# A change to a kernel

A Trainium2 kernel in raw Bass for eight cores. Each change is traced through the code before it is run; then its result is given, and at the end why.

## The inputs

From the reference program:

~~~python
D_MODEL = 1024
BATCH = 1
SEQ = 2048
DEPTH = 1
CHUNK = 64
N_MIXERS = 4
EXPAND = 2
D_INNER = EXPAND * D_MODEL
EPS = 1e-6
CONV_K = 31
FOX_HEAD_DIM = 128
FOX_HEADS = D_INNER // FOX_HEAD_DIM
QUERY_BLOCK = 128
GLA_HEADS = 4
GLA_KEY_DIM = D_INNER // 2
GLA_DK = GLA_KEY_DIM // GLA_HEADS
GLA_DV = D_INNER // GLA_HEADS
GLA_GATE_RANK = 16
GLA_GATE_NORM = 16.0
LRU_CONV_K = 4
LRU_BLOCKS = 16
LRU_BLOCK_W = D_INNER // LRU_BLOCKS
LRU_C = 8.0
kernel_name = "hybrid_interleaved_conv_fox_gla_rglru"
_drawn_inputs = setup_inputs
def setup_inputs(seed: int = 0) -> dict:
    key = jax.random.key(seed)
    ks = iter(jax.random.split(key, 40))
    f32 = jnp.float32
    def nrm(shape, scale):
        return jax.random.normal(next(ks), shape, f32) * scale
    def gain(shape):
        return 1.0 + nrm(shape, 0.01)
    n0, n1, n2, n3 = _count(0), _count(1), _count(2), _count(3)
    E, D = D_INNER, D_MODEL
    a0 = jax.random.uniform(next(ks), (n3, E), f32, 0.9, 0.999)
    s = a0 ** (1.0 / LRU_C)
    lam = jnp.log(s) - jnp.log1p(-s)
    return {
        "x": nrm((BATCH, SEQ, D), 1.0),
        "norm_g": gain((DEPTH, D)),
        "final_g": gain((D,)),
        "conv_w_in": nrm((n0, D, 3 * E), D ** -0.5),
        "conv_w_dw": nrm((n0, CONV_K, E), CONV_K ** -0.5),
        "conv_b_dw": nrm((n0, E), 0.02),
        "conv_ln_g": gain((n0, E)),
        "conv_ln_b": nrm((n0, E), 0.02),
        "conv_w_out": nrm((n0, E, D), E ** -0.5),
        "fox_w_in": nrm((n1, D, 4 * E + FOX_HEADS), D ** -0.5),
        "fox_b_f": 2.0 + nrm((n1, FOX_HEADS), 0.5),
        "fox_w_out": nrm((n1, E, D), E ** -0.5),
        "gla_w_in": nrm((n2, D, 2 * GLA_KEY_DIM + 2 * E), D ** -0.5),
        "gla_w_g1": nrm((n2, D, GLA_GATE_RANK), D ** -0.5),
        "gla_w_g2": nrm((n2, GLA_GATE_RANK, GLA_KEY_DIM), GLA_GATE_RANK ** -0.5),
        "gla_b_g": nrm((n2, GLA_KEY_DIM), 0.02),
        "gla_gn_g": gain((n2, GLA_DV)),
        "gla_w_out": nrm((n2, E, D), E ** -0.5),
        "lru_w_in": nrm((n3, D, 2 * E), D ** -0.5),
        "lru_w_conv": nrm((n3, LRU_CONV_K, E), LRU_CONV_K ** -0.5),
        "lru_b_conv": nrm((n3, E), 0.02),
        "lru_w_a": nrm((n3, LRU_BLOCKS, LRU_BLOCK_W, LRU_BLOCK_W), LRU_BLOCK_W ** -0.5),
        "lru_b_a": nrm((n3, E), 0.02),
        "lru_w_x": nrm((n3, LRU_BLOCKS, LRU_BLOCK_W, LRU_BLOCK_W), LRU_BLOCK_W ** -0.5),
        "lru_b_x": nrm((n3, E), 0.02),
        "lru_lam": lam,
        "lru_w_out": nrm((n3, E, D), E ** -0.5),
    }
def setup_inputs(seed=0):
    import zlib
    import numpy as np
    out = dict(_drawn_inputs(seed))
    spreads = {}
    factors = {'norm_g': 24.663,
     'final_g': 200.0,
     'conv_b_dw': 46.43,
     'conv_ln_g': 200.0,
     'conv_ln_b': 129.333}
    for name, (base, spread) in spreads.items():
        noise = np.random.default_rng([zlib.crc32(name.encode()), seed]).standard_normal(out[name].shape)
        drawn = base * np.exp(spread * noise) if base else spread * noise
        out[name] = __import__('jax').numpy.asarray(drawn.astype(out[name].dtype))
    for name, factor in factors.items():
        out[name] = (out[name] * factor).astype(out[name].dtype)
    return out
~~~

## The kernel

This version passes the check below.

~~~python
from contextlib import ExitStack
import concourse.bass as bass
from concourse import mybir
CORES = 8
P = 128
SEQ = 2048
D = 1024
E = 2048
TAPS = 31
EPS = 1e-6
BLOCKS = E // P
PAIRS = BLOCKS // 2
KD = D // P
TOK = SEQ // CORES
TILES = TOK // P
PAD = 32
T = PAD + TOK
FIRST = PAD - (TAPS - 1)
X_PIECES = 4
KX = KD // X_PIECES
XC = 96
X_COLS = T // XC
BANK = 512
PART_A, PART_B, PART_G = 0, 1, 2
GATES_AFTER_PAIR = (0, 1, 1, 1, 1, 1, 1, 1)
FULL_CHUNKS = (0,)
FULL_GATES = tuple(range(6, 16))
ACT_TAPS = 8
DVE_TAPS = TAPS - ACT_TAPS
ADDS = ACT_TAPS // 2
ACT_STEP, DVE_STEP = 3.9, 3.5
LOOK = 5
RAW, SPLIT, PROD, PACC, SQ, UBANKS = 6, 7, 4, 6, 4, 4
DVE_LO = tuple(range(5))
SHIFT_PAIRS = 2
CENTER_PAIRS = 3
MERGE_AT = 8
Y_GROUPS = [(0, 1), (1, 2)] + [(c, c + 2) for c in range(2, BLOCKS, 2)]
LAST_K = 4
def chunk_order():
    order, gates = [], iter(range(BLOCKS))
    for p in range(PAIRS):
        for blk in (2 * p, 2 * p + 1):
            order += [(PART_B, blk), (PART_A, blk)]
        order += [(PART_G, next(gates)) for _ in range(GATES_AFTER_PAIR[p])]
    return order + [(PART_G, blk) for blk in gates]
ORDER = chunk_order()
N_IN = len(ORDER)
N_ALL = N_IN + BLOCKS
AT = {chunk: i for i, chunk in enumerate(ORDER)}
FULL = [i < N_IN and (i in FULL_CHUNKS or ORDER[i][0] == PART_G and ORDER[i][1] in FULL_GATES) for i in range(N_ALL)]
RAW_GATES = sum(GATES_AFTER_PAIR[:PAIRS - 1])
def nth_split(i):
    return i - sum(FULL[:i])
SPLIT_CHUNKS = [i for i in range(N_ALL) if not FULL[i]]
EARLY = SPLIT_CHUNKS[nth_split(N_IN) + SPLIT - 1] + 1
def lo_on_dve(i):
    return i in DVE_LO
def nth_lo(i):
    return sum(lo_on_dve(j) == lo_on_dve(i) for j in SPLIT_CHUNKS if j < i)
def lo_slot_use(i):
    n = nth_split(i)
    return sum(not lo_on_dve(j) and (nth_split(j) - n) % SPLIT == 0 for j in SPLIT_CHUNKS if j < i) + 1
TAP, MERGE, CENTER = "tap", "merge", "center"
def conv_order():
    order = []
    for p in range(PAIRS):
        for n in range(2 * DVE_TAPS):
            order.append((TAP, p, n // 2, n % 2))
            if p and n == MERGE_AT:
                order += [(MERGE, p - 1, 0, side) for side in range(2)]
            if p == CENTER_PAIRS and n > MERGE_AT and (n - MERGE_AT) % 3 == 0 and (n - MERGE_AT) // 3 <= CENTER_PAIRS:
                order.append((CENTER, (n - MERGE_AT) // 3 - 1, 0, 0))
    return order + [(MERGE, PAIRS - 1, 0, side) for side in range(2)]
CONV = conv_order()
CONV_AT = {step: n for n, step in enumerate(CONV)}
def paced(count, budget, ready, fixed, cost):
    done, until, left = 0, [], 0.0
    for step in range(N_IN):
        left = min(left, 0.0) + budget - fixed(step)
        while done < count and left > 0 and ready(done) <= step:
            done, left = done + 1, left - cost
        until.append(done)
    return until
def split_next(step):
    return not FULL[step + LOOK] and lo_on_dve(step + LOOK)
ACT_UNTIL = paced(2 * ACT_TAPS * PAIRS, ACT_STEP, lambda n: AT[PART_A, 2 * (n // (2 * ACT_TAPS)) + 1] + 2,
                  lambda i: 1.90 * (not FULL[i + LOOK]) + 0.28 * (ORDER[i][0] != PART_A), 0.41)
def adds_ready(products):
    done = 0
    while done < 2 * ADDS * PAIRS:
        p, j, side = done // (2 * ADDS), done % (2 * ADDS) // 2 + 1, done % 2
        if 2 * ACT_TAPS * p + 4 * min(j, ADDS - 1) + 2 * side + 2 > products:
            break
        done += 1
    return done
def dve_ready(n):
    what, p, _, _ = CONV[n]
    if what == MERGE:
        return next((i + 2 for i in range(N_IN) if ACT_UNTIL[i] >= 2 * ACT_TAPS * (p + 1)), N_IN)
    return AT[PART_A, 2 * p + 1] + 1
DVE_UNTIL = paced(len(CONV), DVE_STEP, dve_ready,
                  lambda i: 1.14 * split_next(i) + 0.37 * (ORDER[i][0] == PART_A), 0.40)
def step_of(n):
    return next((i for i in range(N_IN) if DVE_UNTIL[i] > n), N_IN)
def centered_at(p):
    return CONV_AT[(CENTER, p, 0, 0) if p < CENTER_PAIRS else (MERGE, p, 0, 1)]
SHIFT_STEP = step_of(CONV_AT[MERGE, SHIFT_PAIRS - 1, 0, 1]) + 1
SQUARE_STEP = [max(step_of(centered_at(p)) + 1, step_of(centered_at(0)) + 1 + p) for p in range(PAIRS)]
SUM_STEP = [step + 1 for step in SQUARE_STEP]
assert SHIFT_STEP + 2 <= step_of(CONV_AT[TAP, CENTER_PAIRS, 0, 0]) < N_IN
def conv_block_kernel(nc, xT, x_rows, ident_in, vec_in, w_dw, final_g, w_in, w_out, out):
    f32, f32r = mybir.dt.float32, mybir.dt.float32r
    ALU, ACT = mybir.AluOpType, mybir.ActivationFunctionType
    ctx = ExitStack()
    with ctx:
        base = 16512
        used = [base]
        def place(name, cols, dtype, at=None):
            if at is None:
                at = used[0]
                used[0] = at + 4 * cols
            return nc.alloc_sbuf_tensor_at(name, [P, cols], dtype, offset=at)
        act_at = used[0]
        x_sb = place("x_sb", KD * T, f32)
        h = place("h", KD * T, f32)
        h_hi = place("h_hi", KD * T, f32r)
        h_lo = place("h_lo", KD * T, f32r)
        w_raw = place("w_raw", RAW * D, f32)
        w_hi = place("w_hi", SPLIT * D, f32r)
        w_lo = place("w_lo", SPLIT * D, f32r)
        v_at = used[0]
        v = place("v", BLOCKS * T, f32)
        sig = place("sig", 2 * T, f32)
        prod_at = used[0]
        prod = place("prod", PROD * 2 * TOK, f32)
        pacc = place("pacc", PACC * 2 * TOK, f32)
        c_at = used[0]
        conv = place("conv", BLOCKS * TOK, f32)
        gate = place("gate", BLOCKS * TOK, f32)
        ident = place("ident", P, f32)
        wdw = place("wdw", BLOCKS * TAPS, f32)
        vec = place("vec", 3 * BLOCKS + KD, f32)
        ones = place("ones", P, f32)
        ones_e = place("ones_e", P, f32)
        ones_s = place("ones_s", P, f32)
        shift = place("shift", TOK, f32)
        msq = place("msq", TOK, f32)
        diag = place("diag", X_COLS * XC, f32)
        stat = place("stat", 64, f32)
        assert used[0] <= 229344, used[0]
        x_sq = place("x_sq", KD * T, f32, c_at)
        x_sum = place("x_sum", T, f32, prod_at)
        y_hi = place("y_hi", BLOCKS * TOK, f32r, act_at)
        y_lo = place("y_lo", BLOCKS * TOK, f32r, act_at + 4 * BLOCKS * TOK)
        rows = place("rows", TILES * D, f32, v_at)
        fin_g = place("fin_g", D, f32, v_at + 4 * TILES * D)
        sq = place("sq", SQ * 2 * TOK, f32)
        var_bc = place("var_bc", TOK, f32)
        assert used[0] <= 229344, used[0]
        bdw, lng, lnb, nrm = vec[:, 0:16], vec[:, 16:32], vec[:, 32:48], vec[:, 48:56]
        half4, x_eps, x_r = stat[:, 0:4], stat[0:XC, 4:4 + X_COLS], stat[0:XC, 8:8 + X_COLS]
        v_var, v_eps, v_r = stat[:, 24:24 + TILES], stat[:, 12:12 + TILES], stat[:, 14:14 + TILES]
        row_ss, row_eps, row_r = stat[:, 16:20], stat[:, 20:22], stat[:, 22:24]
        u = [ctx.enter_context(nc.psum_tensor(f"u{n}", [P, BANK], f32)) for n in range(UBANKS)]
        acc = [ctx.enter_context(nc.psum_tensor(f"acc{n}", [P, BANK], f32)) for n in range(2)]
        bc_ps = ctx.enter_context(nc.psum_tensor("bc_ps", [P, BANK], f32))
        col_ps = ctx.enter_context(nc.psum_tensor("col_ps", [P, BANK], f32))
        def part(t, n, size):
            return t[:, n * size:(n + 1) * size]
        def hk(t, k, lo=FIRST):
            return t[:, k * T + lo:(k + 1) * T]
        def stationary(t, i, k):
            at = (nth_split(i) % SPLIT) * D + k * P
            return t[:, at:at + P]
        def tap(c, k):
            return v[:, c * T + FIRST + k:c * T + FIRST + k + TOK]
        def weight(c, k):
            return wdw[:, c * TAPS + k:c * TAPS + k + 1]
        def blocks_in(t, g):
            lo, hi = Y_GROUPS[g]
            return t[:, lo * TOK:hi * TOK]
        def blocks_of(t):
            return t.rearrange("p (c t) -> p c t", t=TOK)
        def over(ps, n):
            return ps.unsqueeze(1).broadcast_to([P, n, TOK])
        def sem(name):
            return ctx.enter_context(nc.semaphore(name))
        vec_in_sem, ident_loaded, wdw_in, fin_in = sem("vec_in"), sem("ident_in"), sem("wdw_in"), sem("fin_in")
        x_in = [sem(f"x_in{n}") for n in range(X_PIECES)]
        w_in_sem = [sem(f"w_in{n}") for n in range(RAW)]
        rows_in, rows_out = [sem(f"rows_in{n}") for n in range(TILES)], sem("rows_out")
        const_set, x_squared, x_added, x_col = sem("const_set"), sem("x_squared"), sem("x_added"), sem("x_col")
        x_eps_set, x_rstd, x_diag, x_bc = sem("x_eps_set"), sem("x_rstd"), sem("x_diag"), sem("x_bc")
        x_gained, h_set, h_hi_set, h_lo_set = sem("x_gained"), sem("h_set"), sem("h_hi_set"), sem("h_lo_set")
        hi_set, neg_set, lo_set, mm_done = sem("hi_set"), sem("neg_set"), sem("lo_set"), sem("mm_done")
        lo_added = [sem(f"lo_added{n}") for n in range(SPLIT)]
        sig_ready, v_ready, gate_ready, raw_silu = sem("sig_ready"), sem("v_ready"), sem("gate_ready"), sem("raw_silu")
        prod_ready, pool_added, tap_done = sem("prod_ready"), sem("pool_added"), sem("tap_done")
        conv_done, shift_bc, shift_set, centered = sem("conv_done"), sem("shift_bc"), sem("shift_set"), sem("centered")
        squared, square_used, mean_sq = sem("squared"), sem("square_used"), sem("mean_sq")
        var_set, var_col = sem("var_set"), sem("var_col")
        v_eps_set, v_rstd, v_diag, v_bc = sem("v_eps_set"), sem("v_rstd"), sem("v_diag"), sem("v_bc")
        mean_off, scaled, swished, gated = sem("mean_off"), sem("scaled"), sem("swished"), sem("gated")
        y_hi_set, y_lo_set, out_done = sem("y_hi_set"), sem("y_lo_set"), sem("out_done")
        fin_scaled, summed, row_sq = sem("fin_scaled"), sem("summed"), sem("row_sq")
        row_eps_set, row_rstd, row_done = sem("row_eps_set"), sem("row_rstd"), sem("row_done")
        def wait_loaded(eng, i):
            eng.wait_ge(w_in_sem[i % RAW], 16 * (i // RAW + 1))
        def wait_lo(eng, i):
            if lo_on_dve(i):
                eng.wait_ge(lo_set, nth_lo(i) + 1)
            else:
                eng.wait_ge(lo_added[nth_split(i) % SPLIT], 16 * lo_slot_use(i))
        def wait_used(eng, i):
            eng.wait_ge(mm_done, i + 1)
        def wait_drained(eng, i):
            kind, blk = ORDER[i]
            eng.wait_ge({PART_A: v_ready, PART_B: sig_ready, PART_G: gate_ready}[kind], blk + 1)
        def free_split_slot(eng, i):
            n = nth_split(i)
            if n >= SPLIT:
                wait_used(eng, SPLIT_CHUNKS[n - SPLIT])
        def adds_through(p, j, side):
            return 2 * ADDS * p + 2 * (j - 1) + side + 1
        def taps_through(p, j, side):
            return 2 * DVE_TAPS * p + 2 * j + side + 1
        def wait_centered(eng, p):
            if p < CENTER_PAIRS:
                eng.wait_ge(centered, p + 1)
            else:
                eng.wait_ge(conv_done, 2 * p + 2)
        def source(i):
            if i < N_IN:
                kind, blk = ORDER[i]
                return w_in[kind * BLOCKS + blk]
            return w_out[i - N_IN]
        def wait_raw_free(eng, i):
            if FULL[i]:
                wait_used(eng, i)
            elif lo_on_dve(i):
                eng.wait_ge(lo_set, nth_lo(i) + 1)
            else:
                eng.wait_ge(neg_set, nth_lo(i) + 1)
        block = ctx.enter_context(nc.Block())
        @block.sync
        def _(sp):
            def load_w(i):
                if i >= RAW:
                    wait_raw_free(sp, i - RAW)
                sp.dma_start(part(w_raw, i % RAW, D), source(i)).then_inc(w_in_sem[i % RAW], 16)
            sp.dma_start(vec[:, :], vec_in).then_inc(vec_in_sem, 16)
            for n in range(X_PIECES):
                sp.dma_start(part(x_sb, n, KX * T), xT[n]).then_inc(x_in[n], 16)
            load_w(0)
            sp.dma_start(ident[:, :], ident_in).then_inc(ident_loaded, 16)
            load_w(1)
            sp.dma_start(wdw[:, :], w_dw).then_inc(wdw_in, 16)
            for i in range(2, N_ALL - LAST_K):
                load_w(i)
            sp.wait_ge(conv_done, BLOCKS)
            sp.dma_start(fin_g[:, :], final_g.partition_broadcast(P)).then_inc(fin_in, 16)
            for t in range(TILES):
                sp.dma_start(part(rows, t, D), x_rows[t * P:(t + 1) * P, :]).then_inc(rows_in[t], 16)
            for i in range(N_ALL - LAST_K, N_ALL):
                load_w(i)
            for t in range(TILES):
                for b in range(2):
                    sp.wait_ge(row_done, 2 * t + b + 1)
                    sp.dma_start(out[t * P:(t + 1) * P, b * BANK:(b + 1) * BANK],
                                 part(rows, 2 * t + b, BANK)).then_inc(rows_out, 16)
            sp.wait_ge(rows_out, 2 * TILES * 16)
        @block.scalar
        def _(act):
            def make_hi(i):
                if FULL[i]:
                    return
                wait_loaded(act, i)
                free_split_slot(act, i)
                nc.scalar.activation(part(w_hi, nth_split(i) % SPLIT, D), part(w_raw, i % RAW, D), ACT.Copy)\
                  .then_inc(hi_set, 1)
                if not lo_on_dve(i):
                    nc.scalar.activation(part(w_lo, nth_split(i) % SPLIT, D), part(w_raw, i % RAW, D), ACT.Copy,
                                         scale=-1.0).then_inc(neg_set, 1)
            def drain(i):
                kind, blk = ORDER[i]
                if kind == PART_A:
                    return
                act.wait_ge(mm_done, i + 1)
                if kind == PART_B:
                    if blk >= 2:
                        act.wait_ge(v_ready, blk - 1)
                    nc.scalar.activation(part(sig, blk % 2, T)[:, FIRST:T], u[i % UBANKS][:, FIRST:T], ACT.Sigmoid)\
                      .then_inc(sig_ready, 1)
                else:
                    nc.scalar.activation(part(gate, blk, TOK), u[i % UBANKS][:, 0:TOK],
                                         ACT.Copy if blk < RAW_GATES else ACT.Silu).then_inc(gate_ready, 1)
            def products(lo, hi):
                for r in range(lo, hi):
                    p, n = r // (2 * ACT_TAPS), r % (2 * ACT_TAPS)
                    j, s, side = n // 4, n % 4 // 2, n % 2
                    c, k = 2 * p + s, 2 * j + side
                    if k == 0:
                        act.wait_ge(v_ready, c + 1)
                        if c >= PACC:
                            act.wait_ge(conv_done, c - PACC + 1)
                    if j == 0:
                        dst = part(pacc, c % PACC, 2 * TOK)
                    else:
                        fill = 2 * (ADDS - 1) * p + 2 * (j - 1) + s
                        if side == 0 and fill >= PROD:
                            p0, n0 = (fill - PROD) // (2 * (ADDS - 1)), (fill - PROD) % (2 * (ADDS - 1))
                            act.wait_ge(pool_added, adds_through(p0, n0 // 2 + 1, n0 % 2))
                        dst = part(prod, fill % PROD, 2 * TOK)
                    dst = dst[:, side * TOK:(side + 1) * TOK]
                    if k == 0:
                        nc.scalar.activation(dst, tap(c, k), ACT.Identity, scale=weight(c, k), bias=bdw[:, c:c + 1])\
                          .then_inc(prod_ready, 1)
                    else:
                        nc.scalar.activation(dst, tap(c, k), ACT.Copy, scale=weight(c, k)).then_inc(prod_ready, 1)
            def square(p):
                wait_centered(act, p)
                if p >= SQ:
                    act.wait_ge(square_used, p - SQ + 1)
                nc.scalar.activation(part(sq, p % SQ, 2 * TOK), part(conv, p, 2 * TOK), ACT.Square).then_inc(squared, 1)
            for n in range(X_PIECES):
                act.wait_ge(x_in[n], 16)
                nc.scalar.activation(part(x_sq, n, KX * T), part(x_sb, n, KX * T), ACT.Square).then_inc(x_squared, 1)
            for i in range(LOOK - 1):
                make_hi(i)
            for n in range(X_PIECES):
                act.wait_ge(h_set, n + 1)
                nc.scalar.activation(part(h_hi, n, KX * T), part(h, n, KX * T), ACT.Copy).then_inc(h_hi_set, 1)
            make_hi(LOOK - 1)
            act.wait_ge(wdw_in, 16)
            for i in range(N_IN):
                if i:
                    drain(i - 1)
                make_hi(i + LOOK)
                products(ACT_UNTIL[i - 1] if i else 0, ACT_UNTIL[i])
                if i == SHIFT_STEP + 1:
                    act.wait_ge(shift_bc, 1)
                    nc.scalar.activation(shift[:, :], bc_ps[:, 0:TOK], ACT.Copy).then_inc(shift_set, 1)
                for p in range(PAIRS):
                    if SQUARE_STEP[p] == i:
                        square(p)
            drain(N_IN - 1)
            products(ACT_UNTIL[N_IN - 1], 2 * ACT_TAPS * PAIRS)
            for p in range(PAIRS - 1):
                if SQUARE_STEP[p] >= N_IN:
                    square(p)
            for i in range(N_IN + LOOK, EARLY):
                make_hi(i)
            act.wait_ge(gate_ready, RAW_GATES)
            nc.scalar.activation(gate[:, 0:RAW_GATES * TOK], gate[:, 0:RAW_GATES * TOK], ACT.Silu).then_inc(raw_silu, 1)
            square(PAIRS - 1)
            act.wait_ge(square_used, PAIRS)
            nc.scalar.activation(msq[:, :], bc_ps[:, 0:TOK], ACT.Square).then_inc(mean_sq, 1)
            def swish(g):
                act.wait_ge(scaled, g + 1)
                for c in range(*Y_GROUPS[g]):
                    nc.scalar.activation(part(conv, c, TOK), part(conv, c, TOK), ACT.Silu,
                                         scale=lng[:, c:c + 1], bias=lnb[:, c:c + 1]).then_inc(swished, 1)
            def split_y(g):
                act.wait_ge(gated, g + 1)
                if g == 0:
                    wait_used(act, N_IN - 1)
                nc.scalar.activation(blocks_in(y_hi, g), blocks_in(conv, g), ACT.Copy).then_inc(y_hi_set, 1)
            swish(0)
            for g in range(len(Y_GROUPS)):
                if g + 1 < len(Y_GROUPS):
                    swish(g + 1)
                split_y(g)
                if g >= 2 and EARLY + g - 2 < N_ALL:
                    make_hi(EARLY + g - 2)
            for i in range(EARLY + len(Y_GROUPS) - 2, N_ALL):
                make_hi(i)
            for t in range(TILES):
                for b in range(2):
                    act.wait_ge(summed, 2 * t + b + 1)
                    nc.scalar.activation(u[2 * t + b][:, :], part(rows, 2 * t + b, BANK), ACT.Square,
                                         accum_out=row_ss[:, 2 * t + b:2 * t + b + 1]).then_inc(row_sq, 1)
        @block.vector
        def _(dve):
            def make_lo(i):
                if FULL[i] or not lo_on_dve(i):
                    return
                dve.wait_ge(hi_set, nth_split(i) + 1)
                slot = nth_split(i) % SPLIT
                nc.vector.tensor_tensor(part(w_lo, slot, D), part(w_raw, i % RAW, D),
                                        part(w_hi, slot, D).bitcast(f32), ALU.subtract).then_inc(lo_set, 1)
            def glu(i):
                kind, blk = ORDER[i]
                if kind != PART_A:
                    return
                dve.wait_ge(mm_done, i + 1)
                dve.wait_ge(sig_ready, blk + 1)
                nc.vector.tensor_tensor(part(v, blk, T)[:, FIRST:T], u[i % UBANKS][:, FIRST:T],
                                        part(sig, blk % 2, T)[:, FIRST:T], ALU.mult).then_inc(v_ready, 1)
            def conv_steps(lo, hi):
                for what, p, j, side in CONV[lo:hi]:
                    c = 2 * p + side
                    if what == TAP:
                        conv_tap(p, j, side, c)
                    elif what == MERGE:
                        dve.wait_ge(pool_added, adds_through(p, ADDS, side))
                        dve.wait_ge(tap_done, taps_through(p, DVE_TAPS - 1, side))
                        nc.vector.tensor_tensor(part(conv, c, TOK), part(conv, c, TOK),
                                                part(pacc, c % PACC, 2 * TOK)[:, 0:TOK], ALU.add).then_inc(conv_done, 1)
                    else:
                        dve.wait_ge(shift_set, 1)
                        dve.wait_ge(conv_done, 2 * p + 2)
                        piece = blocks_of(part(conv, p, 2 * TOK))
                        nc.vector.tensor_tensor(piece, piece, over(shift[:, :], 2), ALU.subtract).then_inc(centered, 1)
            def conv_tap(p, j, side, c):
                a, k = acc[side][:, 0:TOK], ACT_TAPS + j
                if j:
                    dve.wait_ge(tap_done, taps_through(p, j - 1, side))
                else:
                    dve.wait_ge(v_ready, c + 1)
                    if p:
                        dve.wait_ge(tap_done, taps_through(p - 1, DVE_TAPS - 1, side))
                if j == 0 and p < CENTER_PAIRS:
                    nc.vector.tensor_scalar(a, tap(c, k), weight(c, k), None, op0=ALU.mult).then_inc(tap_done, 1)
                elif j == 0:
                    dve.wait_ge(shift_set, 1)
                    nc.vector.scalar_tensor_tensor(out=a, in0=tap(c, k), scalar=weight(c, k), in1=shift[:, :],
                                                   op0=ALU.mult, op1=ALU.subtract).then_inc(tap_done, 1)
                else:
                    nc.vector.scalar_tensor_tensor(out=a if j < DVE_TAPS - 1 else part(conv, c, TOK), in0=tap(c, k),
                                                   scalar=weight(c, k), in1=a, op0=ALU.mult, op1=ALU.add)\
                      .then_inc(tap_done, 1)
            nc.vector.memset(half4, -0.5).then_inc(const_set, 1)
            nc.vector.memset(ones[:, :], 1.0).then_inc(const_set, 1)
            nc.vector.memset(ones_e[:, :], 1.0 / E).then_inc(const_set, 1)
            nc.vector.memset(ones_s[:, :], 1.0 / (2 * P * SHIFT_PAIRS)).then_inc(const_set, 1)
            for n in range(1, X_PIECES):
                dve.wait_ge(x_squared, n + 1)
                if n > 1:
                    dve.wait_ge(x_added, n - 1)
                nc.vector.tensor_tensor(part(x_sq, 0, KX * T), part(x_sq, 0, KX * T), part(x_sq, n, KX * T), ALU.add)\
                  .then_inc(x_added, 1)
            dve.wait_ge(x_added, X_PIECES - 1)
            nc.vector.tensor_tensor(x_sum[:, :], x_sq[:, 0:T], x_sq[:, T:2 * T], ALU.add).then_inc(x_added, 1)
            dve.wait_ge(x_col, 1)
            nc.vector.tensor_scalar(x_eps, col_ps[0:XC, 0:X_COLS], 1.0 / D, EPS, op0=ALU.mult, op1=ALU.add)\
              .then_inc(x_eps_set, 1)
            dve.wait_ge(ident_loaded, 16)
            dve.wait_ge(x_rstd, 1)
            for n in range(X_COLS):
                nc.vector.tensor_scalar(diag[0:XC, n * XC:(n + 1) * XC], ident[0:XC, 0:XC], x_r[:, n:n + 1], None,
                                        op0=ALU.mult).then_inc(x_diag, 1)
            make_lo(0)
            make_lo(1)
            dve.wait_ge(x_bc, 1)
            for n in range(X_PIECES + 1):
                if n < X_PIECES:
                    dve.wait_ge(x_gained, KX * (n + 1))
                    piece = part(h, n, KX * T).rearrange("p (k t) -> p k t", t=T)
                    nc.vector.tensor_tensor(piece, piece, bc_ps[:, 0:T].unsqueeze(1).broadcast_to([P, KX, T]), ALU.mult)\
                      .then_inc(h_set, 1)
                if n:
                    dve.wait_ge(h_hi_set, n)
                    nc.vector.tensor_tensor(part(h_lo, n - 1, KX * T), part(h, n - 1, KX * T),
                                            part(h_hi, n - 1, KX * T).bitcast(f32), ALU.subtract).then_inc(h_lo_set, 1)
            for i in range(2, LOOK):
                make_lo(i)
            dve.wait_ge(wdw_in, 16)
            for i in range(N_IN):
                if i:
                    glu(i - 1)
                make_lo(i + LOOK)
                conv_steps(DVE_UNTIL[i - 1] if i else 0, DVE_UNTIL[i])
            conv_steps(DVE_UNTIL[N_IN - 1], len(CONV))
            dve.wait_ge(mean_sq, 1)
            nc.vector.tensor_tensor(var_bc[:, :], col_ps[:, 0:TOK], msq[:, :], ALU.subtract).then_inc(var_set, 1)
            dve.wait_ge(var_set, 1)
            for t in range(TILES):
                nc.vector.scalar_tensor_tensor(out=diag[:, t * P:(t + 1) * P], in0=var_bc[:, t * P:(t + 1) * P], scalar=1.0,
                                               in1=ident[:, :], op0=ALU.mult, op1=ALU.mult,
                                               accum_out=v_var[:, t:t + 1]).then_inc(var_col, 1)
            dve.wait_ge(var_col, TILES)
            nc.vector.tensor_scalar(v_eps, v_var, EPS, None, op0=ALU.add).then_inc(v_eps_set, 1)
            dve.wait_ge(v_rstd, 1)
            for t in range(TILES):
                nc.vector.tensor_scalar(diag[:, t * P:(t + 1) * P], ident[:, :], v_r[:, t:t + 1], None, op0=ALU.mult)\
                  .then_inc(v_diag, 1)
            def take_mean_off(g):
                piece, n = blocks_of(blocks_in(conv, g)), Y_GROUPS[g][1] - Y_GROUPS[g][0]
                nc.vector.tensor_tensor(piece, piece, over(bc_ps[:, 0:TOK], n), ALU.subtract).then_inc(mean_off, 1)
            def scale(g):
                piece, n = blocks_of(blocks_in(conv, g)), Y_GROUPS[g][1] - Y_GROUPS[g][0]
                dve.wait_ge(mean_off, g + 1)
                nc.vector.tensor_tensor(piece, piece, over(col_ps[:, 0:TOK], n), ALU.mult).then_inc(scaled, 1)
            def apply_gate(g):
                hi = Y_GROUPS[g][1]
                dve.wait_ge(swished, hi)
                dve.wait_ge(raw_silu, 1)
                dve.wait_ge(gate_ready, max(hi, RAW_GATES))
                nc.vector.tensor_tensor(blocks_in(conv, g), blocks_in(conv, g), blocks_in(gate, g), ALU.mult)\
                  .then_inc(gated, 1)
            def split_y(g):
                dve.wait_ge(y_hi_set, g + 1)
                nc.vector.tensor_tensor(blocks_in(y_lo, g), blocks_in(conv, g), blocks_in(y_hi, g).bitcast(f32),
                                        ALU.subtract).then_inc(y_lo_set, 1)
            for g in range(4):
                take_mean_off(g)
            dve.wait_ge(v_bc, 1)
            scale(0)
            scale(1)
            for g in range(len(Y_GROUPS)):
                apply_gate(g)
                if g + 2 < len(Y_GROUPS):
                    if g + 4 < len(Y_GROUPS):
                        take_mean_off(g + 4)
                    scale(g + 2)
                split_y(g)
            dve.wait_ge(fin_in, 16)
            nc.vector.tensor_scalar(fin_g[:, :], fin_g[:, :], float(D) ** 0.5, None, op0=ALU.mult).then_inc(fin_scaled, 1)
            for t in range(TILES):
                dve.wait_ge(rows_in[t], 16)
                for b in range(2):
                    dve.wait_ge(out_done, 2 * t + b + 1)
                    nc.vector.tensor_tensor(part(rows, 2 * t + b, BANK), u[2 * t + b][:, :], part(rows, 2 * t + b, BANK),
                                            ALU.add).then_inc(summed, 1)
                dve.wait_ge(row_sq, 2 * t + 2)
                nc.vector.tensor_scalar(row_eps[:, t:t + 1], row_ss[:, 2 * t:2 * t + 1], row_ss[:, 2 * t + 1:2 * t + 2],
                                        float(D) * EPS, op0=ALU.add, op1=ALU.add).then_inc(row_eps_set, 1)
                dve.wait_ge(row_rstd, t + 1)
                dve.wait_ge(fin_scaled, 1)
                for b in range(2):
                    half = part(rows, 2 * t + b, BANK)
                    nc.vector.scalar_tensor_tensor(out=half, in0=half, scalar=row_r[:, t:t + 1],
                                                   in1=part(fin_g, b, BANK), op0=ALU.mult, op1=ALU.mult)\
                      .then_inc(row_done, 1)
        @block.gpsimd
        def _(pool):
            pool.wait_ge(vec_in_sem, 16)
            for k in range(KD):
                if k % KX == 0:
                    pool.wait_ge(x_in[k // KX], 16)
                nc.gpsimd.tensor_scalar(part(h, k, T), part(x_sb, k, T), nrm[:, k:k + 1], 1.0,
                                        op0=ALU.mult, op1=ALU.mult).then_inc(x_gained, 1)
            pool.wait_ge(const_set, 1)
            pool.wait_ge(x_eps_set, 1)
            nc.gpsimd.tensor_tensor(x_r, x_eps, half4[0:XC, 0:X_COLS], ALU.pow).then_inc(x_rstd, 1)
            def add_lo(i):
                if FULL[i] or lo_on_dve(i):
                    return
                pool.wait_ge(neg_set, nth_lo(i) + 1)
                slot = nth_split(i) % SPLIT
                pool.dma_start(part(w_lo, slot, D), source(i), accum_op=ALU.add).then_inc(lo_added[slot], 16)
            def add_products(lo, hi):
                for n in range(lo, hi):
                    p, j, side = n // (2 * ADDS), n % (2 * ADDS) // 2 + 1, n % 2
                    total = part(pacc, (2 * p + side) % PACC, 2 * TOK)
                    if j < ADDS:
                        pool.wait_ge(prod_ready, 2 * ACT_TAPS * p + 4 * j + 2 * side + 2)
                        if j > 1:
                            pool.wait_ge(pool_added, adds_through(p, j - 1, side))
                        fill = 2 * (ADDS - 1) * p + 2 * (j - 1) + side
                        nc.gpsimd.tensor_tensor(total, total, part(prod, fill % PROD, 2 * TOK), ALU.add)\
                          .then_inc(pool_added, 1)
                    else:
                        pool.wait_ge(pool_added, adds_through(p, ADDS - 1, side))
                        nc.gpsimd.tensor_tensor(total[:, 0:TOK], total[:, 0:TOK], total[:, TOK:2 * TOK], ALU.add)\
                          .then_inc(pool_added, 1)
            for i in range(DVE_LO[-1] + 1, LOOK):
                add_lo(i)
            for i in range(N_IN):
                add_lo(i + LOOK)
                add_products(adds_ready(ACT_UNTIL[i - 1]) if i else 0, adds_ready(ACT_UNTIL[i]))
            add_products(adds_ready(ACT_UNTIL[N_IN - 1]), 2 * ADDS * PAIRS)
            for i in range(N_IN + LOOK, EARLY):
                add_lo(i)
            pool.wait_ge(v_eps_set, 1)
            nc.gpsimd.tensor_tensor(v_r, v_eps, half4[:, 0:TILES], ALU.pow).then_inc(v_rstd, 1)
            for i in range(EARLY, N_ALL):
                add_lo(i)
            for t in range(TILES):
                pool.wait_ge(row_eps_set, t + 1)
                nc.gpsimd.tensor_tensor(row_r[:, t:t + 1], row_eps[:, t:t + 1], half4[:, 0:1], ALU.pow).then_inc(row_rstd, 1)
        @block.tensor
        def _(pe):
            pe.wait_ge(const_set, 4)
            pe.wait_ge(x_added, X_PIECES)
            for n in range(X_COLS):
                last = nc.tensor.matmul(col_ps[0:XC, n:n + 1], x_sum[:, n * XC:(n + 1) * XC], ones[:, 0:1],
                                        start=True, stop=True)
            last.then_inc(x_col, 1)
            pe.wait_ge(x_diag, X_COLS)
            for n in range(X_COLS):
                last = nc.tensor.matmul(bc_ps[:, n * XC:(n + 1) * XC], ones[0:XC, :], diag[0:XC, n * XC:(n + 1) * XC],
                                        start=True, stop=True)
            last.then_inc(x_bc, 1)
            def project(i):
                lo = PAD if ORDER[i][0] == PART_G else FIRST
                to = u[i % UBANKS][:, 0:TOK] if lo == PAD else u[i % UBANKS][:, FIRST:T]
                if i >= UBANKS:
                    wait_drained(pe, i - UBANKS)
                if FULL[i]:
                    wait_loaded(pe, i)
                    for k in range(KD):
                        if i == 0 and k % KX == 0:
                            pe.wait_ge(h_set, k // KX + 1)
                        at = (i % RAW) * D + k * P
                        last = nc.tensor.matmul(to, w_raw[:, at:at + P], hk(h, k, lo), start=k == 0, stop=k == KD - 1)
                else:
                    wait_lo(pe, i)
                    for k in range(KD):
                        if i == SPLIT_CHUNKS[0] and k % KX == 0:
                            pe.wait_ge(h_lo_set, k // KX + 1)
                        for n, (w, hp) in enumerate(((w_hi, h_hi), (w_hi, h_lo), (w_lo, h_hi))):
                            last = nc.tensor.matmul(to, stationary(w, i, k), hk(hp, k, lo),
                                                    start=k == 0 and n == 0, stop=k == KD - 1 and n == 2)
                last.then_inc(mm_done, 1)
            def sum_for_shift():
                for c in range(2 * SHIFT_PAIRS):
                    pe.wait_ge(conv_done, c + 1)
                    last = nc.tensor.matmul(bc_ps[:, 0:TOK], ones_s[:, :], part(conv, c, TOK),
                                            start=c == 0, stop=c == 2 * SHIFT_PAIRS - 1)
                last.then_inc(shift_bc, 1)
            def add_sums(p):
                wait_centered(pe, p)
                if p == 0:
                    pe.wait_ge(shift_set, 1)
                for side in range(2):
                    nc.tensor.matmul(bc_ps[:, 0:TOK], ones_e[:, :], part(conv, 2 * p + side, TOK),
                                     start=p == 0 and side == 0, stop=p == PAIRS - 1 and side == 1)
                pe.wait_ge(squared, p + 1)
                for side in range(2):
                    last = nc.tensor.matmul(col_ps[:, 0:TOK], ones_e[:, :], part(sq, 2 * (p % SQ) + side, TOK),
                                            start=p == 0 and side == 0, stop=p == PAIRS - 1 and side == 1)
                last.then_inc(square_used, 1)
            for i in range(N_IN):
                project(i)
                if i == SHIFT_STEP:
                    sum_for_shift()
                for p in range(PAIRS):
                    if SUM_STEP[p] == i:
                        add_sums(p)
            for p in range(PAIRS):
                if SUM_STEP[p] >= N_IN:
                    add_sums(p)
            pe.wait_ge(v_diag, TILES)
            for t in range(TILES):
                last = nc.tensor.matmul(col_ps[:, t * P:(t + 1) * P], ones[:, :], diag[:, t * P:(t + 1) * P],
                                        start=True, stop=True)
            last.then_inc(v_bc, 1)
            def wait_y(k):
                pe.wait_ge(y_lo_set, next(g for g, (lo, hi) in enumerate(Y_GROUPS) if k < hi) + 1)
            def out_step(k, t, b, last_k):
                i = N_IN + k
                for n, (yp, w) in enumerate(((y_hi, w_hi), (y_lo, w_hi), (y_hi, w_lo))):
                    at = (nth_split(i) % SPLIT) * D + b * BANK
                    last = nc.tensor.matmul(u[2 * t + b][:, :], yp[:, k * TOK + t * P:k * TOK + (t + 1) * P],
                                            w[:, at:at + BANK], start=k == 0 and n == 0, stop=last_k and n == 2)
                return last
            for i in range(N_IN - UBANKS, N_IN):
                wait_drained(pe, i)
            for k in range(BLOCKS - LAST_K):
                wait_lo(pe, N_IN + k)
                wait_y(k)
                for t in range(TILES):
                    for b in range(2):
                        last = out_step(k, t, b, False)
                last.then_inc(mm_done, 1)
            for t in range(TILES):
                for b in range(2):
                    for k in range(BLOCKS - LAST_K, BLOCKS):
                        if t == 0 and b == 0:
                            wait_lo(pe, N_IN + k)
                            wait_y(k)
                        last = out_step(k, t, b, k == BLOCKS - 1)
                    last.then_inc(out_done, 1)
def kernel(**inputs):
    import numpy as np
    import concourse.bacc as bacc
    from concourse import mybir as mb
    from concourse.bass_utils import run_bass_kernel_spmd
    def arr(name):
        return np.asarray(inputs[name])
    def by_partition(a):
        return np.ascontiguousarray(a.reshape(-1, P).T)
    x = arr("x")
    tokens = x.reshape(SEQ, D)
    padded = np.concatenate([np.zeros((PAD, D), tokens.dtype), tokens])
    shared = {
        "ident": np.eye(P, dtype=np.float32),
        "vec": np.ascontiguousarray(np.concatenate(
            [by_partition(arr("conv_b_dw")[0]), by_partition(arr("conv_ln_g")[0]),
             by_partition(arr("conv_ln_b")[0]), by_partition(arr("norm_g")[0])], axis=1)),
        "w_dw": np.ascontiguousarray(
            arr("conv_w_dw")[0].reshape(TAPS, BLOCKS, P).transpose(2, 1, 0).reshape(P, BLOCKS * TAPS)),
        "final_g": np.ascontiguousarray(arr("final_g")),
        "w_in": np.ascontiguousarray(
            arr("conv_w_in")[0].reshape(KD, P, 3 * BLOCKS, P).transpose(2, 1, 0, 3).reshape(3 * BLOCKS, P, KD * P)),
        "w_out": np.ascontiguousarray(arr("conv_w_out")[0].reshape(BLOCKS, P, D)),
    }
    in_maps = []
    for core in range(CORES):
        mine = padded[core * TOK:core * TOK + T]
        in_maps.append({
            "xT": np.ascontiguousarray(
                mine.reshape(T, X_PIECES, KX, P).transpose(1, 3, 2, 0).reshape(X_PIECES, P, KX * T)),
            "x_rows": np.ascontiguousarray(tokens[core * TOK:(core + 1) * TOK]), **shared})
    nc = bacc.Bacc("TRN2", target_bir_lowering=False, num_devices=1)
    names = ("xT", "x_rows", "ident", "vec", "w_dw", "final_g", "w_in", "w_out")
    args = [nc.dram_tensor(f"{n}_dram", in_maps[0][n].shape, mb.dt.from_np(in_maps[0][n].dtype),
                           kind="ExternalInput").ap() for n in names]
    out = nc.dram_tensor("out_dram", (TOK, D), mb.dt.float32, kind="ExternalOutput").ap()
    conv_block_kernel(nc, *args, out)
    r = run_bass_kernel_spmd(nc, [{f"{n}_dram": m[n] for n in names} for m in in_maps], core_ids=list(range(CORES)))
    return np.concatenate([r.results[core]["out_dram"] for core in range(CORES)]).reshape(x.shape)
~~~

## The check

Each version is built for the chip and then run in the instruction-level simulator with its race detector on. The run must end, and the outputs must be finite and agree with the reference within bounds. A version can fail by a data race, a semaphore race, a deadlock, NaN or inf, wrong values, a read of memory that it has not written, or a refusal by the build. The simulator fills memory that was never written with NaN and refuses most reads of bytes that still belong to an earlier tile.

## Change 1, to the kernel above

~~~diff
--- before.py
+++ after.py
@@ -25,13 +25,13 @@
 GATES_AFTER_PAIR = (0, 1, 1, 1, 1, 1, 1, 1)
 FULL_CHUNKS = (0,)
 FULL_GATES = tuple(range(6, 16))
-ACT_TAPS = 8
+ACT_TAPS = 12
 DVE_TAPS = TAPS - ACT_TAPS
 ADDS = ACT_TAPS // 2
-ACT_STEP, DVE_STEP = 3.9, 3.5
-LOOK = 5
+ACT_STEP, DVE_STEP = 3.4, 3.4
+LOOK = 4
 RAW, SPLIT, PROD, PACC, SQ, UBANKS = 6, 7, 4, 6, 4, 4
-DVE_LO = tuple(range(5))
+DVE_LO = tuple(i for i in range(4 * BLOCKS) if i < 5 or i % 2 == 0)
 SHIFT_PAIRS = 2
 CENTER_PAIRS = 3
 MERGE_AT = 8
@@ -85,7 +85,7 @@
 def split_next(step):
     return not FULL[step + LOOK] and lo_on_dve(step + LOOK)
 ACT_UNTIL = paced(2 * ACT_TAPS * PAIRS, ACT_STEP, lambda n: AT[PART_A, 2 * (n // (2 * ACT_TAPS)) + 1] + 2,
-                  lambda i: 1.90 * (not FULL[i + LOOK]) + 0.28 * (ORDER[i][0] != PART_A), 0.41)
+                  lambda i: 0.95 * (not FULL[i + LOOK]) * (1 if lo_on_dve(i + LOOK) else 2) + 0.28 * (ORDER[i][0] != PART_A), 0.41)
 def adds_ready(products):
     done = 0
     while done < 2 * ADDS * PAIRS:
@@ -472,6 +472,8 @@
                 make_lo(i + LOOK)
                 conv_steps(DVE_UNTIL[i - 1] if i else 0, DVE_UNTIL[i])
             conv_steps(DVE_UNTIL[N_IN - 1], len(CONV))
+            for i in range(N_IN + LOOK, EARLY):
+                make_lo(i)
             dve.wait_ge(mean_sq, 1)
             nc.vector.tensor_tensor(var_bc[:, :], col_ps[:, 0:TOK], msq[:, :], ALU.subtract).then_inc(var_set, 1)
             dve.wait_ge(var_set, 1)
@@ -515,6 +517,10 @@
                         take_mean_off(g + 4)
                     scale(g + 2)
                 split_y(g)
+                if g >= 2 and EARLY + g - 2 < N_ALL:
+                    make_lo(EARLY + g - 2)
+            for i in range(EARLY + len(Y_GROUPS) - 2, N_ALL):
+                make_lo(i)
             dve.wait_ge(fin_in, 16)
             nc.vector.tensor_scalar(fin_g[:, :], fin_g[:, :], float(D) ** 0.5, None, op0=ALU.mult).then_inc(fin_scaled, 1)
             for t in range(TILES):
@@ -565,8 +571,6 @@
                         pool.wait_ge(pool_added, adds_through(p, ADDS - 1, side))
                         nc.gpsimd.tensor_tensor(total[:, 0:TOK], total[:, 0:TOK], total[:, TOK:2 * TOK], ALU.add)\
                           .then_inc(pool_added, 1)
-            for i in range(DVE_LO[-1] + 1, LOOK):
-                add_lo(i)
             for i in range(N_IN):
                 add_lo(i + LOOK)
                 add_products(adds_ready(ACT_UNTIL[i - 1]) if i else 0, adds_ready(ACT_UNTIL[i]))
~~~

### Trace

1. The diff, hunk by hunk.
 - Constants: ACT_TAPS 8→12 (DVE_TAPS 19, ADDS 6), pacing steps, LOOK 5→4, and DVE_LO becomes chunks 0–4 plus every even chunk to 62. These touch prod, pacc, w_lo, lo_set, neg_set and lo_added.
 - ACT_UNTIL's fixed cost changes; only the pacing moves.
 - The vector queue gains make_lo for N_IN+LOOK..EARLY-1 before `mean_sq`.
 - It gains make_lo inside the y loop and after it.
 - The pool queue loses the loop `range(DVE_LO[-1] + 1, LOOK)`.

2. Chunk numbers. ORDER holds pair 0 (indices 0–3, no gate), then per pair four chunks and one gate: pair 1 is 4–7 with gate 0 at 8, pair 2 is 9–12 with gate 1 at 13, up to pair 7 at 34–37 with gate 6 at 38. Gates 7–15 are 39–47. N_IN = 48, N_ALL = 64. FULL: chunk 0, gates 6–15 = 38–47. Split chunks are 1–37 (n = 0–36) and 48–63 (n = 37–52). EARLY = SPLIT_CHUNKS[37+7-1]+1 = chunk 54+1 = 55. RAW_GATES = 6.

3. Removed pool loop: with LOOK 4 the prologue covers chunks 0–3, all in DVE_LO. Vector makes 0, 1, then `range(2, LOOK)` makes 2, 3. Scalar prologue makes 0–2, then `make_hi(LOOK - 1)` = 3. Nothing is lost; the loop would have been empty.

4. Are all lo parts made, once each? Chunks 4..51 come from the main loops (i+LOOK for i 0..47), 52–54 from the pre-EARLY loops, on scalar, vector and pool. Y_GROUPS has 2+7 = 9 groups; in-loop g = 2..8 gives EARLY+0..6 = 55..61, then EARLY+7 = 62, 63. Vector covers 52, 54, 56, 58, 60, 62; pool takes odd ones. Counts of nth_lo: order is ascending on each engine, so lo_set is consistent.

5. lo_slot_use(i) counts earlier non-DVE chunks with the same slot, plus one; matches the add_lo increments on lo_added[slot]. For n=4 (chunk 5, odd, not in DVE_LO): use 1, wait 16. n=11 (chunk 12) even uses lo_set. n=18 (chunk 19): use 2, wait 32. Sound, one increment source in flight per slot, since neg_set for the later chunk follows free_split_slot.

6. w_lo slot reuse on vector. make_lo waits only `hi_set >= nth_split(i)+1`. Scalar's make_hi does `wait_used` of the slot's former chunk before writing hi, so hi_set carries mm_done order. In the former use the w_lo was written by DMA; its completion was waited by the tensor engine before the matmul. Covered transitively.

7. w_raw release. `wait_raw_free` for a DVE chunk waits lo_set, after both the scalar read of hi and the vector read. For an odd chunk it waits neg_set, after both scalar reads. Does hi_set ordering hold for neg chunks? The activations are in FIFO order, and neg_set comes after hi. The load of FULL slots waits mm_done. Unchanged.

8. Deadlock question with the sync queue: load_w(i) waits on chunk i-6. Chunks 60–63 are loaded after `conv_done >= 16`; 52, 53 are loaded before it. load_w(59) waits raw of 53: odd, neg_set of 53, made by scalar's pre-EARLY loop. load_w(58) waits chunk 52: lo_set, vector's pre-EARLY loop, after all conv steps. load_w(60) waits 54, also pre-EARLY. load_w(61) waits 55: scalar at g=2, odd.

 load_w(62) waits 56: lo_set, vector at g=3 in the y loop. Scalar's make_hi(56) is at g=3 after split_y(3). Vector at g=3: split_y(3) waits y_hi_set 4, then make_lo(56) waits hi_set. Slot reuse: chunk 55 is n=44, whose slot was n=37 = chunk 48; wait_used(48) needs mm_done 49, i.e. out step k=0.

9. Does the new y-loop wait close a cycle? Scalar at g=2: make_hi(55) needs mm_done 49: wait_lo(48) and wait_y(0) → y_lo_set 1. Vector split_y(0) came at g=0. make_hi(56) at g=3 needs chunk 49, k=1: group 1, done. Chunk 57 at g=4 needs chunk 50, k=2, group 2: split_y(2) on vector at g=2, before make_lo(55), a no-op. At g=5 make_hi(58) needs k=3, group 2. At g=6 chunk 59 needs k=4, group 3. At g=7 chunk 60 needs k=5 (group 3); at g=8 chunk 61 needs k=6 (group 4). Then 62 needs k=7, group 4, and 63 k=8, group 5. All were split by vector before. Vector at g=3 stalls on hi_set(56), which needs scalar split_y(3), needing gated 4: done at apply_gate(3). Loads for 62 need lo_set(56); 63 needs neg_set(57). No cycle there.

10. The tensor queue before out steps: wait_lo(N_IN+k) for k=0..6, chunks 48–54, all pre-EARLY. Vector's make_lo(52) waits hi_set, scalar's make_hi(52), whose slot was n=34 = chunk 35: mm_done 36, in project. make_hi(48) slot n=30, chunk 31. make_lo(48), at vector i=44, waits hi of 48; its load waits chunk 42, FULL: mm_done 43. At vector i=44, glu(43) has passed, no part A. Scalar make_hi(48) at its i=44 after drain(43), needing project 43. Project 42 needs only drained 38 and load of 42 (waits 36, even, lo_set). Fine. Chunk 51 at i=47: the load waits chunk 45's matmul, done before drain(46). Chunk 52, 53: loads wait 46, 47.

11. Main loop LOOK=4 with RAW=6: chunk i+4 loads once chunk i-2 is released. At i=40, chunk 44 FULL skips. At i=38 all FULL. Split chunk i+4 slot needs n-7, chunk i-3, and drain(i-1) came first: satisfied except for pacing-independent project progress, which needs drained i-7. No cycle.

12. Products with ADDS=6. pool's fill = 10p+2(j-1)+side; scalar's fill is the same with s: `2*(ADDS-1)*p+2*(j-1)+s`. n = 0..23, j = n//4 = 0..5, k = 2j+side ≤ 11; DVE k = 12+0..18 = 30. prod_ready for j, s: 24p+4j+2s+2. Matches. For j=1 pool also reads pacc, written in j=0: earlier FIFO products, covered by prod_ready. Final add j=6 waits adds_through(p,5,side). adds_ready uses min(j,5): consistent. Scalar reuse wait: fill 4 (p=0, j=3, s=0) waits fill 0's add: adds_through(0,1,0)=1. Fill 14 at p=1, j=3, s=0: p0=1, n0=0, adds_through(1,1,0)=13. Pool order per pair is 12 adds: right.

13. Pool add deadlock: pool runs adds_ready(ACT_UNTIL[i]) behind add_lo(i+4). Scalar in products at step i waits pool_added for fills four earlier. Pool's add_lo(i+4) waits neg_set, issued by scalar's make_hi before products at the same i. Adds at step i wait products issued through step i. Scalar at i waiting for an add whose products belong to step i: pool issues it in the same step's list in order, products already made. adds_ready breaks on the needed count; add at j=1, side 0 needs 24p+6 products; scalar fill 4 is at product 24p+12. Available. The final adds block nothing.

 Across pairs: fill 10 (p=1, j=1, s=0) waits p0=0, n0=6: adds_through(0,4,0)=7, long available. pacc reuse: c ≥ 6 waits conv_done c-5, vector's merge; dve_ready for the merge places it where ACT_UNTIL ≥ 24(p+1), +2. Merge waits pool adds.

14. Does the scalar wait on conv_done tangle? Products of pair 3 (c=6) wait conv_done 1, merge of pair 0, which sits in vector's pair 1 after tap n=8, at whatever step. Conversely vector's merge(p-1) waits pool adds from scalar. Vector blocked at step i could stall make_lo/glu, hence PE and drains. If scalar at step i runs pair-3 products before vector's step for merge 0, then vector progress between needs glu/make_lo(later), needing scalar's later steps: a cycle. Pacing matters. ACT budget 3.4: in the main phase, per five steps (A fixed 0, others 0.28): split odd make costs 1.90, even 0.95. Per 5 steps: 17 − 0.28·3 − 7.1 ≈ 9.0, about 22 products; a pair has 24, so scalar lags about five and a half steps per pair. Vector per five steps: 17 − 1.14·2.5 − 0.74 ≈ 13.4, about 33.5 steps versus 38 taps plus merges 2 (plus centres). So vector needs about 6 steps per pair.

 Scalar starts pair 0 at AT[A,1]+2 = 5; pair 3 starts after 72 products, near step 5+16 = 21. Vector starts at step 4; merge 0 lies at index 38+9 = 47, about 7 steps: step 11–12. Margin about nine steps. Pair 7 starts after 168 products near step 41 or earlier, since from step 34 chunks are FULL (i+4 ≥ 38) and the rate is 8 per step: by step 34 about 130 products; pair 7 begins near 39. It needs conv_done 9, merge of pair 4 (c=8), in vector's pair 5, index about 38·5+9+8+3 = 210. Vector by step 34: 30·6.7 ≈ 200, then 8.3 per step: step 35–36. Ahead.

15. The assert: `SHIFT_STEP + 2 <= step_of(TAP,3,0,0)`. Merge 1 second side index: pair 0 38, pair 1 38+2, pair 2 nine taps then two merges: index 38+40+9+1 = 88. TAP 3 first: 38+40+40 = 118. Thirty entries separate them, needing step difference ≥ 3 (SHIFT_STEP = step_of+1, +2). At 6–8 per step thirty entries span 3.6–5 steps, so it holds. CENTER positions: n−8 = 3, 6, 9, in n < 38: fit. Merge 0's own gate: dve_ready asks ACT_UNTIL ≥ 24(p+1), +2. Scalar finishes pair 0 near step 5+5 = 10, ready at about 12; merge 1 finishes near 16+2 = 18, vector index 88 near 4+13 = 17, so about step 18. Pair 2's tap at readiness AT[A,5]+1 = 12. TAP 3: ≥ AT[A,7]+1 = 17, index 118 near step 22. Holds.

16. Scalar's shift wait: at i = SHIFT_STEP+1 scalar waits shift_bc, PE after project(SHIFT_STEP), waiting conv_done 4; vector issues that at step SHIFT_STEP−1. PE project does not wait on later scalar steps. Vector's shift_set user comes at SHIFT_STEP+2 or after. Pool's `accum_op` DMA after neg_set is the same form with one writer.

17. New same-engine neighbour: make_lo(52) and make_lo(54) follow conv_steps ending in the last merges; no shared bytes. In the y loop w_lo (offset past h_lo) could meet y_hi/y_lo: y spans act_at + 2·16·256·4 = 32,768 bytes; x_sb+h+h_hi+h_lo is 4·8·288·4 = 36,864 bytes. y stays before w_raw. Operands are SBUF f32 with an f32r output, as for earlier chunks.

18. A finer deadlock: vector's pre-EARLY make_lo(52) waits scalar make_hi(52), which sits after `square(p)` for p<7 with SQUARE_STEP ≥ 48. square(6) waits conv_done 14 and square_used 3: vector's conv is already issued. No cycle. Scalar's final square(7) waits conv_done 16, before. mean_sq follows square_used 8: PE add_sums, independent of 52. Pool's v_eps wait is after 53.

19. Weighing: the riskiest new access is vector's write of w_lo in the y loop, closed by `dve.wait_ge(hi_set, nth_split(i) + 1)` behind scalar's free_split_slot. Values change only by summation grouping and by an exact subtraction. The remaining doubt is the hand-estimated pacing in steps 14 and 15. The forecast is that the version passes.

Verdict before the run: it passes the check (chance of passing: 84 in 100).

### Result

The version passed the check. It also gave the right result on a Trainium2 chip.

## Why change 1 passed

A near version deadlocked:

~~~text
DeadlockException: Deadlock detected!
simulate(): machine quiescent with 18 timeline(s) still parked — deadlock:
  Core 0: PE is stuck at I-3467 (EventSemaphore, just before kernel.py:658): lo_set (Sem131) is 26 and must be >= 27. Everything found on this core that adds to it has run; DVE I-1792 (TensorTensor, kernel.py:390) is the last in program order.
  Core 0: PL is stuck at I-2144 (TensorT
~~~

From that version to this one:

~~~diff
--- before.py
+++ after.py
@@ -473,4 +473,6 @@
                 conv_steps(DVE_UNTIL[i - 1] if i else 0, DVE_UNTIL[i])
             conv_steps(DVE_UNTIL[N_IN - 1], len(CONV))
+            for i in range(N_IN + LOOK, EARLY):
+                make_lo(i)
             dve.wait_ge(mean_sq, 1)
             nc.vector.tensor_tensor(var_bc[:, :], col_ps[:, 0:TOK], msq[:, :], ALU.subtract).then_inc(var_set, 1)
~~~

The place most easily broken is chunks 52 to 54, which lie between the main loops and the y loop. `EARLY` is 55, and the main loops stop at chunk 51. Chunks 52 and 54 are even, so `lo_on_dve` hands their low parts to Vector, and the added `for i in range(N_IN + LOOK, EARLY)` before `mean_sq` makes them. The rule comes from the code: `wait_lo` counts every Vector chunk by `nth_lo(i) + 1`, so each counted chunk needs one increment of `lo_set`.

The count through chunk 50 is 22: chunks 1 to 4, the sixteen even chunks 6 to 36, then 48 and 50. Chunks 52, 54, 56, 58, 60 and 62 need 23 to 28. The near version lacks the loop, so only 56, 58, 60 and 62 add, giving 26. That is the message's value: `lo_set` "is 26 and must be >= 27", the count for chunk 60, the first wait of the last out section.

By the code, the waits for 52 to 58 were met by increments belonging to later chunks, so chunks 52 and 54 would have been multiplied with low parts never made for them. The run stopped before any value was compared.

The trace in hindsight. The forecast was right. Step 4 decided it, by accounting for every chunk from 4 on, on every engine, 52 and 54 included; steps 8 and 10 used that.

Step 6 is false: "In the former use the w_lo was written by DMA". Vector's chunks 8 and 10 reuse slots of chunks 1 and 3, whose low parts Vector wrote; `free_split_slot` still orders the reuse.

Step 15 is false three times. "AT[A,5]+1 = 12" should be 13, "AT[A,7]+1 = 17" should be 18, and thirty entries at 8 per step span 3.75 steps, not 3.6. The assert still holds.

Steps 14 and 15 rested on estimated pacing; the simulator pass settles that doubt for the build and that run, and the chip result was right.

To carry over. When a change moves chunks from one engine's path to another under a counted semaphore, list every chunk in every loop segment, the stretch between main loop and tail included, and match its increments to the highest count waited for.
